# A change to a kernel

A Trainium2 kernel in Tile. Each change is traced through the code before it is run; then its result is given, and at the end why.

## The inputs

From the reference program:

~~~python
D_MODEL = 1024
BATCH = 1
SEQ = 1024
DEPTH = 4
N_MIXERS = 3
EPS = 1e-6
N_A = (DEPTH + 2) // 3
N_B = (DEPTH + 1) // 3
N_C = DEPTH // 3
HG_HEADS = 8
HG_DK = D_MODEL // HG_HEADS
HG_DV = D_MODEL // HG_HEADS
HG_CHUNK = 64
HG_IN = 4 * D_MODEL
SW_HEADS = 16
SW_KV_HEADS = 4
SW_GROUP = SW_HEADS // SW_KV_HEADS
SW_DH = 64
SW_WINDOW = 128
SW_BLOCK = 128
SW_QW = SW_HEADS * SW_DH
SW_KVW = SW_KV_HEADS * SW_DH
SW_IN = 2 * SW_QW + 2 * SW_KVW
ROPE_THETA = 10000.0
POS_OFFSET_MAX = 4096
GD_QK_HEADS = 8
GD_V_HEADS = 16
GD_DK = 128
GD_DV = 128
GD_CONV = 4
GD_CHUNK = 64
GD_QKW = GD_QK_HEADS * GD_DK
GD_VW = GD_V_HEADS * GD_DV
GD_QKV = 2 * GD_QKW + GD_VW
GD_IN = GD_QKV + GD_VW + 2 * GD_V_HEADS
kernel_name = 'hybrid_hgrn2_swa_sink_gdn_interleaved'
~~~

The reference program's inputs, by name, type and shape:

~~~text
x: float32 [1, 1024, 1024]
c: float32 [1, 1024]
positions: int32 [1, 1024]
hgrn_lb: float32 [4, 1024]
ada_w: float32 [4, 1024, 3072]
ada_b: float32 [4, 3072]
norm_g: float32 [4, 1024]
hg_in_w: float32 [2, 1024, 4096]
hg_out_w: float32 [2, 1024, 1024]
hg_onorm: float32 [2, 128]
sw_in_w: float32 [1, 1024, 2560]
sw_out_w: float32 [1, 1024, 1024]
sw_qnorm: float32 [1, 64]
sw_knorm: float32 [1, 64]
sw_sinks: float32 [1, 16]
gd_in_w: float32 [1, 1024, 6176]
gd_out_w: float32 [1, 2048, 1024]
gd_conv_w: float32 [1, 4, 4096]
gd_a_log: float32 [1, 16]
gd_dt_bias: float32 [1, 16]
gd_onorm: float32 [1, 128]
~~~

## The kernel

This version passes the check below. Parts that the changes do not touch are left out, as marked.

~~~python
import math
from contextlib import ExitStack, nullcontext
import numpy as np
import concourse.bass as bass
import concourse.tile as tile
from concourse import mybir
from concourse.masks import make_identity
from concourse._compat import with_exitstack
F32 = mybir.dt.float32
F32R = mybir.dt.float32r
BF16 = mybir.dt.bfloat16
I32 = mybir.dt.int32
# ... lines 13 to 17 left out
P = 128
T = 1024
D = 1024
KT = D // P
HT = 512
NC = HT // P
EPS = 1e-6
RSQRT_MAGIC = float(0x5F3759DF)
RAW, WB = 3, 4
NB = {"n_acc": 1, "n_sq": 2}
GB = {"k": 5, "q": 4, "kt": 4, "v": 4, "tmp": 2, "tb": 4, "of": 2, "f256": 4, "ot": 1}
SB = {"q": 2, "tmp": 4, "qhi": 2, "pth": 2, "sm": 2, "zs": 2, "of": 3}
EO, EW, EV = 60, 150, 300
PRH, PRS, PR = 150, 200, (150, 150)
# ... lines 32 to 34 left out
AO = ((2, True), (0, True), 0, D, (3, True), (1, True))
ZL = ((2, 1), (3, 0)), ((3, 1), (4, 0)), ((4, 1), (5, 0)), ((5, 1), (6, 0)), ((6, 1),), ((7, 0),), ((7, 1),), ()
def drain(g):
    for _ in g:
        pass
def chain(*gs):
    for g in gs:
        yield from g
def take(g, n):
    for _ in range(n):
        c = next(g, None)
        if c is None:
            return
        yield c
def weave(tc, *streams):
    live = [[g, tot, b, e - b, b, pr] for g, tot, b, e, pr in streams]
    while live:
        s = min(live, key=lambda x: x[4])
        if s[5]:
            with tc.high_priority(offset=s[5]):
                c = next(s[0], None)
        else:
            c = next(s[0], None)
        if c is None:
            live.remove(s)
        else:
            s[4] += c * s[3] / s[1]
class Trunk:
    def __init__(self, ctx, tc, ins):
        self.ctx, self.tc, self.nc, self.ins = ctx, tc, tc.nc, ins
        pool = lambda name, bufs=1, **k: ctx.enter_context(tc.tile_pool(name=name, bufs=bufs, **k))
        self.const = pool("const")
        self.big = pool("big")
        self.wp = pool("wp")
        self.adap = pool("adap")
        self.sm = pool("sm")
        self.ps = pool("ps", space=PSUM)
        self.np_, self.pb, self.pw, self.pe = 0, 3, 0, 0
        self.dram = pool("dram", space=bass.MemoryType.DRAM)
        self.xd = self.dram.tile([D, T], F32, name="xd")
        self.od = [self.dram.tile([D * (1 + n), T], F32, name=f"od{n}") for n in range(2)]
        self.pd = self.dram.tile([D, T], F32, name="pd")
        self.zd = self.dram.tile([2 * D, T], F32, name="zd")
        self.hhi, self.hlo = [None, None], [None, None]
# ... lines 79 to 81 left out
    def hslot(self, name):
        return self.big.tile([P, KT, HT], F32R, name=name, tag="h", bufs=4)
    def xslot(self, name, dt=F32):
        return self.big.tile([P, KT, HT], dt, name=name, tag="x", bufs=2)
    def open_x(self, hf):
        self.x[hf] = self.xslot(f"x{hf}")
    def early(self, g, pe=0):
        self.pw, self.pe = EW, pe
        with self.tc.high_priority(offset=EO):
            drain(g)
        self.pw = self.pe = 0
    def open_norm(self):
        self.nst = ExitStack()
        self.np = self.nst.enter_context(self.tc.tile_pool(name="np", bufs=1, reuse_waits="tile", side="right"))
    def spill_x(self, hf):
        sl = slice(hf * HT, (hf + 1) * HT)
        self.nc.sync.dma_start(self.xd.rearrange("(k p) t -> p k t", p=P)[:, :, sl], self.x[hf])
    def fill_x(self, hf):
        sl = slice(hf * HT, (hf + 1) * HT)
        self.open_x(hf)
        self.nc.sync.dma_start(self.x[hf], self.xd.rearrange("(k p) t -> p k t", p=P)[:, :, sl])
    def burst(self):
        return self.tc.high_priority(offset=BURST)
# ... lines 105 to 114 left out
        return self.ps.tile([P, HT], F32, name=name, tag=tag, bufs=bufs)
    def proj_ps(self, name):
        self.np_ = (self.np_ + 1) % self.pb
        return self.psum("ta" if self.np_ == 2 else "proj", name, 1 if self.np_ == 2 else 2)
    def rsqrt(self, x, n, tag, pool=None):
        nc, pool = self.nc, pool or self.sm
        y = pool.tile([P, n], F32, name="rs_y", tag=tag + "y", bufs=2)
        t = pool.tile([P, n], F32, name="rs_t", tag=tag + "t", bufs=2)
        nc.vector.tensor_scalar(y.bitcast(I32), x.bitcast(I32), -0.5, RSQRT_MAGIC, ALU.mult, ALU.add)
        for _ in range(3):
            nc.vector.scalar_tensor_tensor(t, y, -0.5, x, ALU.mult, ALU.mult)
# ... lines 126 to 137 stand in the diff
        with self.tc.high_priority(offset=self.pw):
            nc.sync.dma_start(raw, src)
            if scale is None:
                nc.scalar.copy(hi, raw)
                nc.vector.tensor_tensor(lo, raw, hi.bitcast(F32), ALU.subtract)
            else:
                nc.scalar.activation(hi, raw, AF.Copy, scale=scale)
                nc.vector.scalar_tensor_tensor(lo, raw, scale, hi.bitcast(F32), ALU.mult, ALU.subtract)
            n = self.tc.cur_priority
        self.tc.cur_priority = n + self.pw
        return hi, lo
    def load_cols(self, w, c0, scale=None):
# ... lines 150 to 155 stand in the diff
    def mm3(self, out, a, b, start, stop):
        mm = self.nc.tensor.matmul
        mm(out, a[0], b[0], start=start, stop=False)
        mm(out, a[0], b[1], start=False, stop=False)
        self.mm = mm(out, a[1], b[0], start=False, stop=stop)
    def setup(self, tmp):
        nc, const, ins = self.nc, self.const, self.ins
        self.ident = const.tile([P, P], F32, name="ident")
        make_identity(nc, self.ident)
# ... lines 165 to 167 left out
        rows = tmp.tile([96, P], F32, name="rows")
# ... lines 169 to 173 left out
        brows = tmp.tile([96, P], F32, name="brows")
        nc.sync.dma_start(brows, ins["ada_b"].rearrange("l (k p) -> (l k) p", p=P))
        self.par = const.tile([P, 96], F32, name="par")
        pt = self.psum("tr", "par_ps", 1)
        nc.tensor.transpose(pt[:, :75], rows[:75, :], self.ident[:75, :75])
        nc.tensor.transpose(pt[:, 128:224], brows, self.ident[:96, :96])
# ... lines 180 to 185 left out
        m = tmp.tile([P, 8], F32, name="lb_m")
        e = tmp.tile([P, 4, 8], F32, name="lb_e")
        s = tmp.tile([P, 8], F32, name="lb_s")
# ... lines 189 to 207 left out
    def conv_taps(self, sp):
# ... lines 209 to 211 left out
        pt = self.psum("tr", "taps_ps", 1)
        nc.tensor.transpose(pt[:, :P], rows, self.ident)
# ... lines 214 to 237 left out
    def load_x(self, sp, hf):
# ... lines 239 to 243 left out
        for c in range(NC):
            tt, ts = hf * NC + c, slice(c * P, (c + 1) * P)
            xt = sp.tile([P, D], F32, name="x_in", tag="x_in", bufs=3)
            nc.sync.dma_start(xt, x[tt * P:(tt + 1) * P, :])
            sq = sp.tile([P, D], F32, name="x_sq", tag="x_sq", bufs=1)
            nc.scalar.activation(sq, xt, AF.Square, accum_out=ssq[:, c:c + 1])
            for g in range(2):
                pt = self.proj_ps("x_ps")
                for k in range(4):
                    nc.tensor.transpose(pt[:, k * P:(k + 1) * P], xt[:, (4 * g + k) * P:(4 * g + k + 1) * P], self.ident)
                dst = self.x[hf][:, 4 * g:4 * g + 4, ts]
                src = pt.rearrange("p (k t) -> p k t", k=4)
                (nc.scalar.copy if n % 2 else nc.vector.tensor_copy)(dst, src)
                n += 1
        return ssq
# ... lines 259 to 274 stand in the diff
        pi = sp.tile([8, P], I32, name="pos_i", tag="pos_i", bufs=1)
        pf = sp.tile([8, P], F32, name="pos_f", tag="pos_f", bufs=1)
        nc.sync.dma_start(pi, ins["positions"].rearrange("o (n p) -> (o n) p", p=P))
        nc.vector.tensor_copy(pf, pi)
        pt = self.psum("tr", "pos_ps", 1)
        nc.tensor.transpose(pt[:, :8], pf, self.ident[:8, :8])
        pos = sp.tile([P, 8], F32, name="pos", tag="pos", bufs=1)
# ... lines 282 to 286 left out
        ang = tmp("ang")
        nc.vector.tensor_tensor(ang, pos[:, :, None].to_broadcast([P, 8, 32]), invf[:, None, :].to_broadcast([P, 8, 32]), ALU.mult)
        n_ = tmp("rev")
        big = 12582912.0
# ... lines 291 to 298 left out
        cs = tmp("cs")
# ... lines 300 to 307 left out
        for nm, sc in (("sw_qnorm", 0.125), ("sw_knorm", 1.0)):
# ... lines 309 to 315 left out
            for a in range(2):
                o = slice(a * 32, a * 32 + 32)
# ... lines 318 to 321 left out
            self.rope.append(self.dram.tile([P, 1024], F32, name="rope_" + nm))
            nc.gpsimd.dma_start(self.rope[-1], cs_)
    def ada_first(self, i, sp, steps):
        nc = self.nc
        w = self.ins["ada_w"][i].rearrange("(k p) n -> p k n", p=P)
        for part, pe in steps:
            wk = self.hslot("ada_w0").bitcast(F32)
# ... lines 329 to 331 left out
            if pe:
                pr = self.psum("lev", "ada_row", 2)
                for k in range(KT):
                    nc.tensor.matmul(pr[0:1, :], self.cT[:, k:k + 1], wk[:, k, :], start=k == 0, stop=k == KT - 1)
                acc = acc[0:1, :]
                nc.scalar.copy(acc, pr[0:1, :])
            else:
                for k in range(KT):
# ... lines 340 to 347 left out
    def ada(self, i, parts):
# ... lines 349 to 352 left out
        for part in parts:
            acc = self.adap.tile([P, HT], F32, name="ada_acc", tag="acc", bufs=1)
            for k in range(KT):
                wt = self.wp.tile([P, HT], F32, name="ada_w", tag="raw", bufs=RAW)
# ... lines 357 to 359 left out
            at = self.wp.tile([P, HT], F32, name="ada_t", tag="raw", bufs=RAW)
            nc.vector.transpose(at, acc)
            nc.vector.tensor_reduce(red[:, part - p0, :], at.rearrange("p (j r) -> p j r", r=32), AX.X, ALU.add)
            if part == parts[-1]:
# ... lines 364 to 366 left out
                for m in range(4):
                    ms = slice(m * 32, (m + 1) * 32)
# ... lines 369 to 372 left out
    def ada_cols(self, i, part, acc):
# ... lines 374 to 377 left out
        c0 = part * 4
        nc.vector.tensor_tensor(self.mod[:, i, c0:c0 + 4], pm[:, 0:4], self.adab[:, i * 24 + c0:i * 24 + c0 + 4], ALU.add)
        if part in (2, 3):
            self.scales(i, c0 - 8, 4)
# ... lines 382 to 388 left out
    def norm_stats(self, hf, ssq=None):
        nc = self.nc
        x = self.x[hf]
        tmp = lambda name: self.np.tile([P, HT], F32, name=name, tag=name, bufs=NB[name])
        ms = self.sm.tile([P, NC], F32, name="n_ms", tag="n_ms", bufs=2)
        if ssq is None:
            acc = tmp("n_acc")
            for k in range(KT):
                if k == 0:
                    nc.scalar.activation(acc, x[:, k, :], AF.Square)
                else:
                    sq = tmp("n_sq")
# ... lines 401 to 406 left out
        nc.vector.tensor_scalar(ms, ssq, 1.0 / D, EPS, ALU.mult, ALU.add)
# ... lines 408 to 413 left out
    def norm_apply(self, i, hf, rb):
        nc = self.nc
        x = self.x[hf]
        self.hhi[hf], self.hlo[hf] = self.hslot("hhi"), self.hslot("hlo")
        hhi, hlo = self.hhi[hf], self.hlo[hf]
        for k in range(KT):
            t = self.psum("lev", "n_t", 2)
            G, S = self.gcol[:, i, k:k + 1], self.shift(i, k)
# ... lines 422 to 425 left out
    def proj_fm(self, w, c0, evac, halves=(0, 1)):
        w = self.pre.pop(c0, None) or self.load_cols(w, c0)
        for hf in halves:
            ps = self.proj_ps("proj_ps")
# ... lines 430 to 438 left out
    def rest(self, i, w_out, ks, os, hf, scale=None):
        ws = [[self.load_w(w_out[k * P:(k + 1) * P, a * HT:(a + 1) * HT], scale) for a in range(2)] for k in ks]
# ... lines 441 to 448 left out
    def gdn(self, i, side):
        nc, ins = self.nc, self.ins
        w_in = ins["gd_in_w"][0].rearrange("(k p) n -> p k n", p=P)
        st = ExitStack()
        gp = st.enter_context(self.tc.tile_pool(name="gdn", bufs=1, reuse_waits="tile"))
        U, H, C = 8, 16, 8
        bufs = GB
# ... lines 456 to 460 left out
        raw = self.wp.tile([P, HT], F32, name="w_raw", tag="raw", bufs=RAW)[:, :KT * 32].rearrange("p (k n) -> p k n", k=KT)
# ... lines 462 to 533 left out
        def conv(dd, hf, ps, ct, out):
            xs = gp.tile([P, HT + 3], F32, name="gd_xs", tag="xs", bufs=2)
# ... lines 536 to 550 left out
            with self.tc.issue_after(last.ins):
                drain(take(self.last, self.parts))
# ... lines 553 to 566 left out
        def proj_kq(u, dd, halves=((0, 1),)):
# ... lines 568 to 602 left out
        def proj_v(u, dd):
            for a in range(2):
                def ev(hf, ps):
                    vT = tl("tb")
                    conv(dd, hf, ps, 16 + 2 * u + a, vT)
                    pt = trans(vT, "vtr_ps")
                    v = dd["v"][a, hf] = tl("v")
                    for c in range(NC):
                        cs = slice(c * P, (c + 1) * P)
                        nc.scalar.activation(v[:, cs], pt[:, cs], AF.Copy, scale=dd["ir"][:, hf * NC + c:hf * NC + c + 1])
                yield from self.proj_fm(w_in, 2 * D + (2 * u + a) * P, ev)
        def proj_z(u, dd, halves=(0, 1)):
            for a in range(2):
                def ev(hf, ps):
                    th = tl("tb")
                    nc.scalar.activation(th, ps, AF.Tanh, scale=0.5)
                    nc.vector.scalar_tensor_tensor(th, th, 1.0, ps, ALU.add, ALU.mult)
                    nc.sync.dma_start(place(self.zd, 2 * u + a, hf), th)
                yield from self.proj_fm(w_in, 4 * D + (2 * u + a) * P, ev, halves)
        def inverse(u, dd):
# ... lines 623 to 684 left out
            lo, up = slice(0, 64), slice(64, 128)
# ... lines 686 to 703 left out
            nc.scalar.copy(Z[R[1], :, 0:32], za[R[1]])
# ... lines 705 to 708 left out
            self.apart([lambda g=g, q=q: nc.tensor.matmul(z[q, g % 8, :], uv[lo, g, up], Z[lo, g, :], start=True, stop=True)
                       for n in range(8) for g, q in ((n, up), (n + 8, lo))])
            for b in (0, 1):
                nc.gpsimd.tensor_copy(uv[R[b], :, R[b]], Uc[R[b]])
            nc.scalar.copy(Z[up, 0:8], z[up])
            nc.vector.tensor_copy(Z[up, 8:16], z[lo])
            yield 2200
            z = bank("z_ps", 64)
            self.apart([lambda g=g, q=q: nc.tensor.matmul(z[q, g % 8, :], Z[up, g, :], uv[up, g, up], start=True, stop=True)
                       for n in range(8) for g, q in ((n + 8, up), (n, lo))])
            nc.scalar.copy(uv[lo, 0:8, up], z[lo])
            nc.vector.tensor_copy(uv[lo, 8:16, up], z[up])
# ... lines 721 to 739 left out
        def scan(u, dd):
            S = None
            f256 = lambda name: gp.tile([P, 256], F32, name="gd_" + name, tag="f256", bufs=bufs["f256"])
            hd = [slice(a * P, (a + 1) * P) for a in range(2)]
            for n in range(C):
# ... lines 745 to 748 left out
                cs = slice(c * P, (c + 1) * P)
                po = self.psum("o", "w_ps", 1)
                qse = None
                if S is not None:
# ... lines 753 to 757 left out
                    for a in range(2):
                        h = 2 * u + a
                        nc.vector.scalar_tensor_tensor(y[:, hd[a]], pks[:, hd[a]], col(ned, h, n), dd["v"][a, hf][:, cs], ALU.mult, ALU.add)
                        nc.scalar.activation(qse[:, hd[a]], pks[:, 256 + a * P:256 + (a + 1) * P], AF.Copy, scale=col(ed, h, n))
                wg, ws = f256("wg"), f256("ws")
                for a in range(2):
                    rhs = y[:, hd[a]] if S is not None else dd["v"][a, hf][:, cs]
                    nc.tensor.matmul(po[:, hd[a]], dd["u"][a, hf][:, cs], rhs, start=True, stop=True)
                    nc.scalar.activation(ws[:, hd[a]], po[:, hd[a]], AF.Copy, scale=col(dd["gw"], a, n))
                    yield 220
                if n < C - 1:
                    pS = self.psum("ta", "S_ps", 1)
                    nc.tensor.matmul(pS[:, 0:256], dd["kt"][hf][:, cs], ws, start=True, stop=True)
                    Sn = gp.tile([P, 256], F32, name="gd_S", tag="S", bufs=2)
                    for a in range(2):
                        if S is None:
                            nc.vector.tensor_copy(Sn[:, hd[a]], pS[:, hd[a]])
                        else:
                            nc.vector.scalar_tensor_tensor(Sn[:, hd[a]], S[:, hd[a]], col(edl, 2 * u + a, n), pS[:, hd[a]], ALU.mult, ALU.add)
                    S = Sn
                    yield 430
                for a in range(2):
                    nc.scalar.activation(wg[:, hd[a]], po[:, hd[a]], AF.Copy, scale=col(dd["gm"], a, n))
                    nc.tensor.matmul(po[:, 256 + a * P:256 + (a + 1) * P], dd["qk"][a, hf][:, cs], wg[:, hd[a]], start=True, stop=True)
                    yield 220
                if qse is not None:
# ... lines 784 to 789 left out
                if c == NC - 1:
                    yield from finish(u, dd, hf, ot, ms)
        w_out, od, on = ins["gd_out_w"][0], self.od[1], self.par[:, 74:75]
        ds = [dict() for _ in range(U)]
        self.parts = 4
        self.early(chain(proj_kq(0, ds[0], ((0,),)), proj_z(1, ds[1], (0,)), proj_z(2, ds[2], (0,))), EV)
        drain(self.last)
        self.spill_x(1)
        decays()
        drain(proj_kq(0, ds[0], ((1,),)))
        weave(self.tc, (inverse(0, ds[0]), 34300, 0, 0.85, 100),
              (chain(proj_z(0, ds[0], (1,)), proj_v(0, ds[0]), proj_z(1, ds[1], (1,)), proj_kq(1, ds[1])), 62400, 0, 1, 0))
        self.pb = 2
        for u in range(U):
            cs = [proj_z(x, ds[x], hv) for x, *hv in ZL[u]]
            tot = 10400 * sum(len(z) - 1 for z in ZL[u])
            if u + 2 < U:
                cs.append(proj_kq(u + 2, ds[u + 2]))
                tot += 20800
            if u + 1 < U:
                cs.append(proj_v(u + 1, ds[u + 1]))
                tot += 20800
            st_ = [(scan(u, ds[u]), 18000, 0, 1, PR[0])]
            if u + 1 < U:
                st_.append((inverse(u + 1, ds[u + 1]), 34300, 0, 1, PR[1]))
            else:
                self.fill_x(0)
                cs += [self.out_load(od, 0, KT, 0, gp, "tmp", 2, (self.zd, "tb", bufs["tb"])), self.out_mm(i, w_out, 0, KT, 0, on), self.out_load(od, 0, KT, 1, gp, "tmp", 2, (self.zd, "tb", bufs["tb"]))]
                tot += 41600
            weave(self.tc, *st_, (chain(*cs), tot, 0, 1, 0), (take(side, NS[2]), NS[2], 0, 1, 0))
        drain(side)
        st.close()
        st = ExitStack()
        tp = st.enter_context(self.tc.tile_pool(name="gdo", bufs=1, reuse_waits="tile"))
        self.fill_x(1)
        yield chain(self.out_mm(i, w_out, 0, KT, 1, on), self.out_load(od, KT, KT, 0, tp, "o_in", 3, (self.zd, "o_z", 3)),
                    self.out_mm(i, w_out, KT, KT, 0, on), self.out_load(od, KT, KT, 1, tp, "o_in", 3, (self.zd, "o_z", 3)))
        yield self.out_mm(i, w_out, KT, KT, 1, on)
        st.close()
        self.pb = 3
    def hgrn2(self, i, side):
        j = i // 3
        w_in = self.ins["hg_in_w"][j].rearrange("(k p) n -> p k n", p=P)
        w_out, od, on = self.ins["hg_out_w"][j], self.od[0], self.par[:, 72 + j:73 + j]
        st = ExitStack()
# ... lines 835 to 841 stand in the diff
            def ev_q(hf, ps):
                sg = tl("tmp")
                nc.scalar.activation(sg, ps, AF.Sigmoid)
                d["q", hf] = mp.tile([P, NG, 48], F32, name="hg_q", tag="q", bufs=bufs["q"])
                gr = lambda x: x.rearrange("p (g t) -> p g t", g=NG)
                nc.vector.tensor_tensor(d["q", hf][:, :, :32], gr(ps), gr(sg), ALU.mult)
            def ev_f(hf, ps):
                f, kg, qf, k0 = tl("f"), tl("kg"), tl("qf"), tl("k0")
                nc.scalar.activation(f, ps, AF.Sigmoid)
                nc.scalar.activation(k0, ps, AF.Sigmoid, scale=-1.0)
                if i:
                    om, lb = self.omlb[:, h:h + 1], self.lb[:, h:h + 1]
                    nc.vector.tensor_scalar(f, f, om, lb, ALU.mult, ALU.add)
                    nc.vector.tensor_scalar(k0, k0, om, None, ALU.mult)
                f2, k2, g2 = (x.rearrange("p (n b) -> p n b", b=2) for x in (f, k0, kg))
                nc.scalar.copy(g2[:, :, 1], k2[:, :, 1])
                nc.vector.tensor_tensor(g2[:, :, 0], k2[:, :, 0], f2[:, :, 1], ALU.mult)
                q = d["q", hf]
                qv = q[:, :, :32].rearrange("p g (n b) -> p g n b", b=2)
                fv, wv = (x.rearrange("p (g n b) -> p g n b", g=NG, b=2) for x in (f, qf))
                nc.vector.tensor_tensor(q[:, :, 32:], qv[:, :, :, 1], fv[:, :, :, 1], ALU.mult)
                nc.vector.tensor_tensor(wv[:, :, :, 0], qv[:, :, :, 0], fv[:, :, :, 0], ALU.mult)
                nc.vector.tensor_tensor(wv[:, :, :, 1], q[:, :, 32:], fv[:, :, :, 0], ALU.mult)
                d["f", hf], d["kg", hf], d["qf", hf], d["k0", hf] = f, kg, qf, k0
            def ev_z(hf, ps):
                sg = tl("tmp")
                nc.scalar.activation(sg, ps, AF.Sigmoid)
                d["zs", hf] = tl("zs")
                nc.vector.tensor_tensor(d["zs", hf], ps, sg, ALU.mult)
            for p in parts:
                yield from self.proj_fm(w_in, "qfvz".index(p) * D + h * P, {"q": ev_q, "f": ev_f, "z": ev_z}[p], halves)
# ... lines 873 to 887 stand in the diff
            h, hf, z = pend.pop()
            rows = (slice(h * P, (h + 1) * P), slice(hf * HT, (hf + 1) * HT))
            t = tl("tmp")
            nc.sync.dma_start(t, self.pd[rows])
            nc.vector.tensor_tensor(v4(z, "c b"), v4(t, "b c"), v4(z, "c b"), ALU.mult)
            nc.sync.dma_start(od[rows], z)
# ... lines 894 to 900 stand in the diff
                def products(*xks):
                    pl = self.psum("lev", "lev_ps", 2)[:, :192 * len(xks)].rearrange("p (n t) -> p n t", t=192)
                    def mm(n, c, g):
                        (x, k), gs = xks[n], slice(g * 32, (g + 1) * 32)
                        return nc.tensor.matmul(pl[gs, n, c * 48:(c + 1) * 48], k[:, c * P + g * 32:c * P + (g + 1) * 32], x[:, 4 * c + g, :], start=True, stop=True)
                    self.tied([lambda n=n, c=c, g=g: mm(n, c, g) for n in range(len(xks)) for c in range(NC) for g in range(4)])
                    return pl
                fv = f.rearrange("p (n b) -> p n b", b=2)
                F = mp.tile([P, HT // 2], F32, name="hg_F", tag="hg_F", bufs=2)
                nc.vector.tensor_tensor(F, fv[:, :, 0], fv[:, :, 1], ALU.mult)
                for l in (1, 3, 5):
                    j = 1 << l
                    nq = HT // (4 * j)
                    qv, kv = (x.rearrange("p (n b j) -> p n b j", b=4, j=j) for x in (qf, kg))
# ... lines 915 to 917 left out
                    X = mp.tile([P, NC * 7 * 32], F32, name="hg_X", tag="hg_X", bufs=bufs["X"])[:, :nq * nx * j]
                    xv = X.rearrange("p (n b j) -> p n b j", b=nx, j=j)
                    nc.scalar.copy(xv[:, :, 0:3, :], qv[:, :, 1:4, :])
                    nc.vector.tensor_tensor(xv[:, :, 3:5, :], qv[:, :, 2:4, :], bc(1, 3, 2), ALU.mult)
                    nc.vector.tensor_tensor(xv[:, :, nx - 1, :], xv[:, :, 4, :], bc(1, 2, 1)[:, :, 0, :], ALU.mult)
                    if j < 32:
                        xg = X.rearrange("p (g t) -> p g t", g=NG)
                        pl = products((xg, kg), (q, k0)) if l == 1 else products((xg, kg))
# ... lines 926 to 935 left out
                    else:
                        for g in range(4):
                            gs = slice(g * 32, (g + 1) * 32)
                            nc.gpsimd.tensor_copy(at[gs, :, gs], A[gs].rearrange("p (c t) -> p c t", c=NC))
                        pl = self.psum("lev", "lev_ps", 2).rearrange("p (c b t) -> p c b t", c=NC, t=32)
                        def mm(c, k, g, x, b):
                            return nc.tensor.matmul(pl[g * 32:(g + 1) * 32, c, b], kg[:, c * P + k * 32:c * P + (k + 1) * 32], xv[:, c, x, :], start=True, stop=True)
                        self.tied([lambda c=c, m=m: mm(c, *m) for c in range(NC) for m in (
                            (0, 3, slice(6, 7), slice(3, 4)), (0, 0, slice(0, 4, 3), slice(1, 3)),
                            (1, 1, slice(1, 5, 3), slice(2, 4)), (2, 2, slice(2, 3), slice(3, 4)))])
                        for k, g, b0, b1 in ((0, 0, 1, 3), (1, 1, 2, 4), (2, 2, 3, 4), (0, 3, 3, 4)):
                            nc.scalar.copy(at[k * 32:(k + 1) * 32, :, b0 * 32:b1 * 32], pl[g * 32:(g + 1) * 32, :, b0:b1, :].rearrange("p c b t -> p c (b t)"))
# ... lines 948 to 955 left out
                    Fn = mp.tile([P, nq], F32, name="hg_F", tag=f"hg_F{l}", bufs=2)
# ... lines 957 to 960 left out
                for c in range(NC):
                    cs = slice(c * P, (c + 1) * P)
                    nc.tensor.transpose(pt[:, cs], kg[:, cs], self.ident)
                yield 436
                kht = tl("kht")
                nc.scalar.copy(kht, pt)
                po = self.psum("o", "o_ps", 1)
                ssq = mp.tile([P, NC], F32, name="hg_ssq", tag="hg_ssq", bufs=2)
                on = tl("tmp")
                for c in range(NC):
                    cs = slice(c * P, (c + 1) * P)
                    if S is not None:
                        nc.tensor.matmul(po[:, cs], qf[:, cs], S, start=True, stop=False)
                    nc.tensor.matmul(po[:, cs], at[:, c, :], v[:, c, :], start=S is None, stop=True)
                    yield 436
# ... lines 976 to 982 stand in the diff
                            nc.vector.scalar_tensor_tensor(Sn, S, F[:, c:c + 1], pS[:, :P], ALU.mult, ALU.add)
                        S = Sn
                        yield 218
                    nc.scalar.activation(on[:, cs], po[:, cs], AF.Square, accum_out=ssq[:, c:c + 1])
                ms = mp.tile([P, NC], F32, name="hg_ms", tag="hg_ms", bufs=2)
                nc.vector.tensor_scalar(ms, ssq, 1.0 / P, EPS, ALU.mult, ALU.add)
                r = self.rsqrt(ms, NC, "hg", mp)
                if h < HA:
                    nc.vector.tensor_tensor(v4(on, "b c"), v4(po, "c b"), r[:, :, None, None].to_broadcast([P, NC, 4, 32]), ALU.mult)
                    ob = tl("tmp")
# ... lines 993 to 996 left out
                    pend.append((h, hf, d["zs", hf]))
                else:
                    nc.vector.tensor_tensor(on.rearrange("p (c t) -> p c t", c=NC), po.rearrange("p (c t) -> p c t", c=NC), r[:, :, None].to_broadcast([P, NC, P]), ALU.mult)
                    pt = self.psum("tr", "ot_ps", 1)
                    for c in range(NC):
                        cs = slice(c * P, (c + 1) * P)
                        nc.tensor.transpose(pt[:, cs], on[:, cs], self.ident)
                    yield 436
                    of = tl("tmp")
                    nc.vector.tensor_tensor(of, pt, d["zs", hf], ALU.mult)
                    ohi, olo = tl("f", F32R), tl("f", F32R)
                    nc.scalar.copy(ohi, of)
                    nc.vector.tensor_tensor(olo, of, ohi.bitcast(F32), ALU.subtract)
                    d["o", hf] = (ohi, olo)
                d["S"] = S
                yield 1
# ... lines 1013 to 1028 stand in the diff
                a = chain(self.out_load(od, 0, HA, 0, mp, "tmp", bufs["tmp"]), a, self.out_load(od, 0, HA, 1, mp, "tmp", bufs["tmp"]))
            weave(self.tc, (mix(H - 1, ds[H - 1], (hf,)), 9250, 0, SPH, PRH), (a, HA * 5200, 0, 1, 0))
            yield self.rest(i, w_out, range(HA, H), [ds[h]["o", hf] for h in range(HA, H)], hf, on)
        st.close()
    def proj_tm(self, ws, evac, tps=range(4)):
        for tp in tps:
            ps = self.proj_ps("projt_ps")
            for t2 in range(2):
                tt = 2 * tp + t2
                hf, ts = tt // 4, slice((tt % 4) * P, (tt % 4 + 1) * P)
                for k in range(KT):
                    w = ws[k // 2]
                    self.mm3(ps[:, t2 * 256:(t2 + 1) * 256], (self.hhi[hf][:, k, ts], self.hlo[hf][:, k, ts]),
                             (w[0][:, k % 2, :], w[1][:, k % 2, :]), k == 0, k == KT - 1)
# ... lines 1043 to 1048 stand in the diff
        hi, lo = self.oo[k0, hf] = self.hslot("o_hi"), self.hslot("o_lo")
        for k in range(nk):
            t = pool.tile([P, HT], F32, name="o_in", tag=tag, bufs=nb)
            nc.sync.dma_start(t, od[(k0 + k) * P:(k0 + k + 1) * P, sl])
            if gates:
                zd, ztag, znb = gates
                z = pool.tile([P, HT], F32, name="o_z", tag=ztag, bufs=znb)
                nc.sync.dma_start(z, zd[(k0 + k) * P:(k0 + k + 1) * P, sl])
# ... lines 1057 to 1059 left out
            nc.scalar.copy(hi[:, k, :], t)
            nc.vector.tensor_tensor(lo[:, k, :], t, hi[:, k, :].bitcast(F32), ALU.subtract)
            yield 1
    def out_mm(self, i, w_out, k0, nk, hf, scale=None):
        hi, lo = self.oo[k0, hf]
        wo = w_out.rearrange("(k p) n -> p k n", p=P)[:, k0:k0 + nk, :]
        for j in range(KT):
            ps = self.proj_ps("outp_ps")
            w = self.load_cols(wo, j * P, scale)
            for k in range(nk):
                a = [x[:, k % 4, :] for x in w[k // 4]]
                self.mm3(ps, a, (hi[:, k, :], lo[:, k, :]), k == 0, k == nk - 1)
# ... lines 1072 to 1074 left out
    def swa(self, i, side):
        nc, ins = self.nc, self.ins
        w_in = ins["sw_in_w"][0].rearrange("(k p) n -> p k n", p=P)
        st = ExitStack()
        sp = st.enter_context(self.tc.tile_pool(name="swa", bufs=1, reuse_waits="tile"))
        G = 4
        bufs = SB
# ... lines 1082 to 1084 left out
        for t, src in zip(tabs, self.rope):
            nc.sync.dma_start(t, src)
# ... lines 1087 to 1090 left out
        nc.vector.tensor_copy(identb, self.ident)
# ... lines 1092 to 1096 left out
        k012 = self.xslot("kst", F32R).rearrange("p (g h) t -> p g (h t)", h=2)
# ... lines 1098 to 1103 left out
        def rotate(tp, ps, cg, sg, out=None):
            p4 = ps.rearrange("p (t h d) -> p t h d", t=2, h=4)
            a, b = tl("tmp"), tl("tmp")
            a4, b4 = (x.rearrange("p (t h d) -> p t h d", t=2, h=4) for x in (a, b))
            bc = lambda tb, s: tb[:, 2 * tp:2 * tp + 2, None, s].to_broadcast([P, 2, 4, s.stop - s.start])
            nc.vector.tensor_tensor(a4, p4, bc(cg, slice(0, 64)), ALU.mult)
            nc.vector.tensor_tensor(b4[:, :, :, 0:32], p4[:, :, :, 32:64], bc(sg, slice(0, 32)), ALU.mult)
            nc.vector.tensor_tensor(b4[:, :, :, 32:64], p4[:, :, :, 0:32], bc(sg, slice(32, 64)), ALU.mult)
            out = a if out is None else out
            nc.vector.tensor_tensor(out, a, b, ALU.add)
            return out
        def sumsq(ps, out):
            sq = tl("tmp")
            nc.scalar.activation(sq, ps, AF.Square)
            nc.vector.tensor_reduce(out, sq.rearrange("p (a d) -> p a d", d=64), AX.X, ALU.add)
        ks = {}
        def ev_k(tp, ps):
            if tp % 2 == 0:
                ks["ms"] = sp.tile([P, 16], F32, name="k_ms", tag="k_ms", bufs=1)
            sumsq(ps, ks["ms"][:, (tp % 2) * 8:(tp % 2) * 8 + 8])
            ks[tp % 2] = rotate(tp, ps, cgk, sgk)
            if tp % 2 == 0:
# ... lines 1126 to 1128 left out
            for n in range(2):
                kr = ks[n].rearrange("p (a d) -> p a d", d=64)
                nc.vector.tensor_tensor(kr, kr, r[:, n * 8:n * 8 + 8, None].to_broadcast([P, 8, 64]), ALU.mult)
                for t2 in range(2):
                    pt = self.psum("tr", "kt_ps", 1)
                    for h in range(4):
                        nc.tensor.transpose(pt[:64, h * P:(h + 1) * P], kr[:, t2 * 4 + h, :], self.ident)
                    t0 = 2 * (tp - 1 + n) + t2
                    ts = slice(t0 * P, (t0 + 1) * P)
                    p4 = pt.rearrange("p (h t) -> p h t", h=4)
                    for dst, src in ((k012[:, :3, ts], p4[:64, :3]), (k3[:, ts], p4[:64, 3])):
                        nc.scalar.copy(dst[:64], src)
                        nc.vector.tensor_tensor(dst[64:], src, dst[:64].bitcast(F32), ALU.subtract)
        def ev_v(tp, ps):
            v2 = slice(2 * tp, 2 * tp + 2)
            p3 = ps.rearrange("p (t n) -> p t n", t=2)
            nc.scalar.copy(v[:, v2, :], p3)
        def proj_q(g, d, tps=range(4)):
            def ev_q(tp, ps):
                hf = tp // 2
                if tp % 2 == 0:
                    d["q"][hf] = tl("q", n=4 * 256)
                    d["ms"] = sp.tile([P, 16], F32, name="q_ms", tag="q_ms", bufs=2)
                sumsq(ps, d["ms"][:, (tp % 2) * 8:(tp % 2) * 8 + 8])
                rotate(tp, ps, cgq, sgq, d["q"][hf][:, (tp % 2) * HT:(tp % 2 + 1) * HT])
                if tp % 2 == 1:
                    nc.vector.tensor_scalar(d["ms"], d["ms"], 1.0 / 64, EPS, ALU.mult, ALU.add)
                    d["rq"][hf] = self.rsqrt(d["ms"], 16, "q", sp)
            yield from self.proj_tm(self.load_tm(w_in, g * 256), ev_q, tps)
        def proj_z(g, d):
            for m in range(2):
                def ev_z(hf, ps):
                    th = tl("tmp")
                    nc.scalar.activation(th, ps, AF.Tanh, scale=0.5)
                    if m == 0:
                        d["zs"][hf] = tl("zs", n=2 * HT).rearrange("p (m t) -> p m t", m=2)
                    nc.vector.scalar_tensor_tensor(d["zs"][hf][:, m, :], th, 1.0, ps, ALU.add, ALU.mult)
                c0 = 1536 + g * 256 + m * P
                yield from self.proj_fm(w_in, c0, ev_z)
        def mix(g, d, halves=(0, 1)):
            vg = v[:, :, g * 64:(g + 1) * 64]
            sk = sink[:, 4 * g:4 * g + 4]
            for n in range(4 * halves[0], 4 * halves[-1] + 4):
                hf, nn = n // 4, n % 4
                k0 = P if n == 0 else 0
                kb = slice((n - 1) * P + k0, (n + 1) * P)
                nk = 256 - k0
                pt = self.psum("tr", "qt_ps", 1)
                for h in range(4):
                    o = nn * 256 + h * 64
                    nc.tensor.transpose(pt[:64, h * P:(h + 1) * P], d["q"][hf][:, o:o + 64], self.ident)
                yield 436
                qhi, qlo = tl("qhi", F32R), qls[n % 2]
                nc.scalar.copy(qhi[:64], pt[:64])
                nc.scalar.copy(qhi[64:], pt[:64])
# ... lines 1184 to 1188 left out
                for hp in range(2):
                    ps = self.psum("lev", "s_ps", 2).rearrange("p (h k) -> p h k", h=2)
                    pss.append(ps)
                    for h2 in range(2):
                        hs = slice((2 * hp + h2) * P, (2 * hp + h2 + 1) * P)
                        nc.tensor.matmul(ps[:, h2, :nk], identb, band[:, k0:256], start=True, stop=False)
# ... lines 1195 to 1197 left out
                    nc.vector.tensor_reduce(m[:, 2 * hp:2 * hp + 2], ps[:, :, :nk], AX.X, ALU.max)
# ... lines 1199 to 1204 left out
                for h in range(4):
                    nc.scalar.activation(sm[:, h, :nk], pss[h // 2][:, h % 2, :nk], AF.Exp, bias=nm[:, h:h + 1], scale=rq[:, h:h + 1], accum_out=den[:, h:h + 1])
# ... lines 1207 to 1213 left out
                for b in range(nkb):
                    pt = self.psum("s", "pt_ps", 1)
                    for h in range(4):
                        nc.tensor.transpose(pt[:, h * P:(h + 1) * P], sm[:, h, b * P:(b + 1) * P], self.ident)
                    yield 436
                    ph = tl("pth")
                    nc.scalar.copy(ph, pt)
                    p4s.append(ph.rearrange("p (m a t) -> p m a t", m=2, a=2))
# ... lines 1222 to 1224 left out
                cs = slice(nn * P, (nn + 1) * P)
                if nn == 0:
                    of = tl("of", n=2 * HT).rearrange("p (m t) -> p m t", m=2)
                nc.vector.tensor_tensor(of[:, :, cs], po, d["zs"][hf][:, :, cs], ALU.mult)
                if nn == 3 and g == G - 1:
                    ohi, olo = tl("of", F32R, 2 * HT), tl("of", F32R, 2 * HT)
                    flat = of.rearrange("p m t -> p (m t)")
                    nc.scalar.copy(ohi, flat)
# ... lines 1233 to 1238 left out
        def proj_v(hf):
            return self.proj_tm(self.load_tm(w_in, 1280), ev_v, (2 * hf, 2 * hf + 1))
        ds = [dict(q=[None, None], zs=[None, None], rq=[None, None]) for _ in range(G)]
        drain(self.last)
        self.early(chain(proj_v(0), proj_q(0, ds[0], (0, 1))))
        self.spill_x(1)
        drain(proj_v(1))
        drain(self.proj_tm(self.load_tm(w_in, 1024), ev_k))
        drain(chain(proj_z(0, ds[0]), proj_q(0, ds[0], (2, 3))))
        w_out, od = ins["sw_out_w"][0], self.od[0]
        for g in range(G - 1):
            weave(self.tc, (mix(g, ds[g]), 28000, 0, 1, PRS), (chain(proj_q(g + 1, ds[g + 1]), proj_z(g + 1, ds[g + 1])), 42000, 0, 1, 0), (take(side, NS[1]), NS[1], 0, 1, 0))
        drain(side)
        KA = 2 * (G - 1)
        for hf in range(2):
            self.fill_x(hf)
        for hf in range(2):
            a = self.out_mm(i, w_out, 0, KA, hf)
            if hf == 0:
                a = chain(self.out_load(od, 0, KA, 0, sp, "tmp", SB["tmp"]), a, self.out_load(od, 0, KA, 1, sp, "tmp", SB["tmp"]))
            weave(self.tc, (mix(G - 1, ds[G - 1], (hf,)), 14000, 0, SPS, PRS), (a, KA * 5200, 0, 1, 0))
            yield self.rest(i, w_out, range(KA, KT), ds[G - 1]["o", hf], hf)
        st.close()
@with_exitstack
def trunk(ctx: ExitStack, tc: tile.TileContext, x, c, positions, hgrn_lb, ada_w, ada_b, norm_g,
          hg_in_w, hg_out_w, hg_onorm, sw_in_w, sw_out_w, sw_qnorm, sw_knorm, sw_sinks,
          gd_in_w, gd_out_w, gd_conv_w, gd_a_log, gd_dt_bias, gd_onorm, out, layers=(0, 1, 2, 3)):
# ... lines 1266 to 1271 left out
    with tc.tile_pool(name="start", bufs=1, reuse_waits="tile") as sp:
        k.setup(sp)
        rb = k.norm_stats(0, k.load_x(sp, 0))
        k.rope_tables(sp)
        for x in AO:
            if isinstance(x, tuple):
                k.ada_first(layers[0], sp, [x])
            elif layers[0] == 0:
                k.preload(hg_in_w[0], (x,))
# ... lines 1281 to 1288 stand in the diff
    for n, i in enumerate(layers):
        nxt = layers[n + 1] if n + 1 < len(layers) else None
        side = iter(())
        if n == 0:
            side = k.ada(i, (4, 5))
        if nxt is not None:
            side = chain(side, k.ada(nxt, (0, 1, 2)), k.ada(nxt, (3, 4, 5)))
        body = (k.hgrn2, k.swa, k.gdn)[i % 3](i, side)
        for hf, t in enumerate(body):
            drain(t)
            if nxt is None:
                k.store_x(out, hf)
            else:
                if hf == 0:
                    k.open_norm()
# ... lines 1304 to 1311 stand in the diff
_INS = ["x", "c", "positions", "hgrn_lb", "ada_w", "ada_b", "norm_g", "hg_in_w", "hg_out_w", "hg_onorm", "sw_in_w",
        "sw_out_w", "sw_qnorm", "sw_knorm", "sw_sinks", "gd_in_w", "gd_out_w", "gd_conv_w", "gd_a_log", "gd_dt_bias",
        "gd_onorm"]
_OUTS = [((1, 1024, 1024), "float32")]
def kernel(**inputs):
    import numpy as _np
    import concourse.bacc as _bacc
    import concourse.tile as _tile
    from concourse import mybir as _mybir
    from concourse.bass_utils import run_bass_kernel_spmd as _run
    nc = _bacc.Bacc("TRN2", target_bir_lowering=False, num_devices=1)
    arrays, args = {}, []
    for name in _INS:
        a = _np.ascontiguousarray(inputs[name])
        arrays[f"in_{name}_dram"] = a
        args.append(nc.dram_tensor(f"in_{name}_dram", a.shape, _mybir.dt.from_np(a.dtype), kind="ExternalInput").ap())
    for n, (shape, dtype) in enumerate(_OUTS):
        dt = _mybir.dt.from_np(_np.dtype(dtype))
        args.append(nc.dram_tensor(f"out_{n}_dram", shape, dt, kind="ExternalOutput").ap())
# ... lines 1331 to 1334 left out
~~~

## The check

Each version is built for the chip and then run in the instruction-level simulator with its race detector on. The run must end, and the outputs must be finite and agree with the reference within bounds. A version can fail by a data race, a semaphore race, a deadlock, NaN or inf, wrong values, a read of memory that it has not written, or a refusal by the build. The simulator fills memory that was never written with NaN and refuses most reads of bytes that still belong to an earlier tile. Tile gives a tile its slot at its first write; tiles of one tag take their slots in the order in which the code first writes them, while other ready work may be reordered; a deadlock over slots is found when the kernel is built. The race detector takes semaphore waits and drains, with what follows from them, as order. Queue order serves between TensorE's matmuls and transposes, except in the row-tile case below; on another engine it does not order a compute instruction's write after an earlier compute instruction's read, whatever the distance. It also counts as data races, when nothing orders them, two engines on one PSUM bank and 32-partition quadrant, reads included; two matmuls from different row tiles of one tiling mode into one bank and quadrant; and two Pool instructions in which different Q7 cores both read or both write the same 16 partitions, the cores being counted from each operand's start partition. A wait on an engine's compute instruction covers its earlier compute instructions. Most reads of SBUF or PSUM bytes last written under another tensor's name are refused, padding included.

## Change 1, to the kernel above

~~~diff
--- before.py
+++ after.py
@@ -126,12 +126,12 @@
             nc.vector.tensor_tensor(t, t, y, ALU.mult)
             nc.vector.scalar_tensor_tensor(y, t, 1.5, y, ALU.add, ALU.mult)
         return y
-    def load_w(self, src, scale=None):
-        nc = self.nc
+    def load_w(self, src, scale=None, pool=None):
+        nc, pool = self.nc, pool or self.wp
         shape = list(src.shape)
         raw = self.wp.tile([P, HT], F32, name="w_raw", tag="raw", bufs=RAW)
-        hi = self.wp.tile([P, HT], F32R, name="w_hi", tag="whi", bufs=WB)
-        lo = self.wp.tile([P, HT], F32R, name="w_lo", tag="wlo", bufs=WB)
+        hi = pool.tile([P, HT], F32R, name="w_hi", tag="whi", bufs=WB)
+        lo = pool.tile([P, HT], F32R, name="w_lo", tag="wlo", bufs=WB)
         raw, hi, lo = (x[:, :math.prod(shape[1:])] for x in (raw, hi, lo))
         if len(shape) == 3:
             raw, hi, lo = (x.rearrange("p (a b) -> p a b", a=shape[1]) for x in (raw, hi, lo))
@@ -150,6 +150,8 @@
         return [self.load_w(w[:, a:min(a + 4, w.shape[1]), c0:c0 + P], scale) for a in range(0, w.shape[1], 4)]
     def load_tm(self, w, c0):
         return [self.load_w(w[:, 2 * a:2 * a + 2, c0:c0 + 256]) for a in range(4)]
+    def load_wide(self, w, c0, pool):
+        return [self.load_w(w[:, k, c0:c0 + HT], None, (None, pool)[k % 2]) for k in range(KT)]
     def preload(self, w, cols):
         w = w.rearrange("(k p) n -> p k n", p=P)
         self.pre.update((c0, self.load_cols(w, c0)) for c0 in cols)
@@ -259,16 +261,16 @@
     def store_x(self, out, hf):
         nc = self.nc
         o = out.rearrange("o t d -> (o t) d")
-        with self.tc.tile_pool(name=f"out{hf}", bufs=1, reuse_waits="tile", side="right") as op:
-            for g in range(2):
-                for c in range(NC):
-                    t0 = (hf * NC + c) * P
-                    xo = op.tile([P, HT], F32, name="x_out", tag="x_out", bufs=5)
-                    pt = self.proj_ps("xo_ps")
-                    for k in range(4):
-                        nc.tensor.transpose(pt[:, k * P:(k + 1) * P], self.x[hf][:, 4 * g + k, c * P:(c + 1) * P], self.ident)
-                    (nc.scalar.copy if c % 2 else nc.vector.tensor_copy)(xo, pt)
-                    nc.sync.dma_start(o[t0:t0 + P, g * HT:(g + 1) * HT], xo)
+        for g in range(2):
+            xs = self.hslot("x_out").bitcast(F32)
+            for c in range(NC):
+                t0 = (hf * NC + c) * P
+                xo = xs[:, c, :]
+                pt = self.proj_ps("xo_ps")
+                for k in range(4):
+                    nc.tensor.transpose(pt[:, k * P:(k + 1) * P], self.x[hf][:, 4 * g + k, c * P:(c + 1) * P], self.ident)
+                (nc.scalar.copy if c % 2 else nc.vector.tensor_copy)(xo, pt)
+                nc.sync.dma_start(o[t0:t0 + P, g * HT:(g + 1) * HT], xo)
     def rope_tables(self, sp):
         nc, ins = self.nc, self.ins
         tmp = lambda name: sp.tile([P, 8, 32], F32, name="rope_" + name)
@@ -835,7 +837,7 @@
         mp = st.enter_context(self.tc.tile_pool(name=f"hg{i}", bufs=1, reuse_waits="tile"))
         nc = self.nc
         H, HA, NG = 8, 7, 4 * NC
-        bufs = {"X": 1, "q": 3, "f": 3, "kg": 3, "qf": 3, "tmp": 3, "v": 3, "zs": 4, "kht": 1, "k0": 2}
+        bufs = {"X": 1, "q": 3, "f": 2, "kg": 3, "qf": 3, "tmp": 3, "zs": 4, "kht": 1, "k0": 2}
         def tl(tag, dt=F32):
             return mp.tile([P, HT], dt, name=f"hg_{tag}", tag=tag, bufs=bufs[tag])
         def proj(h, d, parts, halves=(0, 1)):
@@ -873,15 +875,18 @@
         ats = [mp.tile([P, NC, P], F32, name=f"hg_at{n}") for n in range(2)]
         for t in ats:
             nc.gpsimd.memset(t, 0.0)
-        def proj_v(m, halves=(0, 1)):
-            ws = self.load_tm(w_in, 2 * D + 2 * m * P)
-            for hf in halves:
-                v = mp.tile([P, NC, 256], F32, name="hg_v", tag="v", bufs=bufs["v"])
-                def ev(tp, ps):
-                    nc.scalar.copy(v[:, 2 * (tp % 2):2 * (tp % 2) + 2, :], ps.rearrange("p (c n) -> p c n", c=2))
-                yield from self.proj_tm(ws, ev, (2 * hf, 2 * hf + 1))
-                for h in (2 * m, 2 * m + 1):
-                    ds[h]["v", hf] = v[:, :, (h % 2) * P:(h % 2 + 1) * P]
+        vs, v7 = [None, None], [mp.tile([P, NC, P], F32, name=f"hg_v7{n}") for n in range(2)]
+        def proj_v(m):
+            def ev(tt, ps):
+                hf, c = divmod(tt, NC)
+                if vs[hf] is None:
+                    vs[hf] = self.xslot("hg_v").rearrange("p (c a) n -> p c (a n)", a=2)
+                n = HT - m * P
+                nc.scalar.copy(vs[hf][:, c, m * HT:m * HT + n], ps[:, :n])
+                if m:
+                    nc.scalar.copy(v7[hf][:, c, :], ps[:, n:])
+            return self.proj_wide(self.load_wide(w_in, 2 * D + m * HT, mp), ev, range(2 * NC))
+        value = lambda h, hf: v7[hf] if h == H - 1 else vs[hf][:, :, h * P:(h + 1) * P]
         v4 = lambda x, o: x.rearrange(f"p ({o} r) -> p c b r", c=NC, b=4)
         pend = []
         def gate():
@@ -894,7 +899,8 @@
         def mix(h, d, halves=(0, 1)):
             S = d.get("S")
             for hf in halves:
-                q, f, kg, qf, v = (d[x, hf] for x in ("q", "f", "kg", "qf", "v"))
+                q, f, kg, qf = (d[x, hf] for x in ("q", "f", "kg", "qf"))
+                v = value(h, hf)
                 k0 = d["k0", hf]
                 at = ats[hf]
                 A = mp.tile([P, P], F32, name="hg_A", tag="hg_A", bufs=2)
@@ -976,7 +982,7 @@
                     if not (hf == 1 and c == NC - 1):
                         pS = self.psum("s", "s_ps", 1)
                         nc.tensor.matmul(pS[:, :P], kht[:, cs], v[:, c, :], start=True, stop=True)
-                        Sn = mp.tile([P, P], F32, name="hg_S", tag="hg_S", bufs=3)
+                        Sn = mp.tile([P, P], F32, name="hg_S", tag="hg_S", bufs=2)
                         if S is None:
                             nc.vector.tensor_copy(Sn, pS[:, :P])
                         else:
@@ -1013,16 +1019,21 @@
         ds = [dict() for _ in range(H)]
         drain(self.last)
         gv = proj_v(0)
-        self.early(chain(proj(0, ds[0], "qf", (0,)), take(gv, 8)))
+        self.early(chain(proj(0, ds[0], "qf", (0,)), take(gv, 16)))
+        self.spill_x(1)
         drain(chain(gv, proj(0, ds[0], "qf", (1,))))
         for h in range(H - 1):
             ns = 18 if h == 0 else NS[0]
-            if h % 2 == 0:
-                g = chain(proj(h, ds[h], "z"), proj(h + 1, ds[h + 1], "qfz"))
-            else:
-                g = chain(proj(h + 1, ds[h + 1], "qf"), proj_v((h + 1) // 2))
-            weave(self.tc, (mix(h, ds[h]), 16000, 0, 1, PRH), (g, 41600, 0, 1, 0), (take(side, ns), ns, 0, 1, 0))
+            gs = {0: [(0, "z")], 1: [], H - 2: [(h, "z"), (h + 1, "qfz")]}.get(h, [(h, "z")])
+            if h < H - 2:
+                gs.append((h + 1, "qfz" if h == 0 else "qf"))
+            g, tot = chain(*[proj(x, ds[x], p) for x, p in gs]), 10400 * sum(len(p) for _, p in gs)
+            if h == 1:
+                g, tot = chain(g, proj_v(1)), tot + 41600
+            weave(self.tc, (mix(h, ds[h]), 16000, 0, 1, PRH), (g, tot, 0, 1, 0), (take(side, ns), ns, 0, 1, 0))
         drain(side)
+        for hf in range(2):
+            self.fill_x(hf)
         for hf in range(2):
             a = self.out_mm(i, w_out, 0, HA, hf, on)
             if hf == 0:
@@ -1043,6 +1054,15 @@
                     if k % 4 == 3:
                         yield 1300
             evac(tp, ps)
+    def proj_wide(self, ws, evac, tts):
+        for tt in tts:
+            ps = self.proj_ps("projw_ps")
+            hf, ts = tt // 4, slice((tt % 4) * P, (tt % 4 + 1) * P)
+            for k in range(KT):
+                self.mm3(ps, (self.hhi[hf][:, k, ts], self.hlo[hf][:, k, ts]), ws[k], k == 0, k == KT - 1)
+                if k % 2:
+                    yield 1300
+            evac(tt, ps)
     def out_load(self, od, k0, nk, hf, pool, tag, nb, gates=None):
         nc = self.nc
         sl = slice(hf * HT, (hf + 1) * HT)
@@ -1281,8 +1301,7 @@
         drain(k.norm_apply(layers[0], 0, rb))
         k.last = k.norm_apply(layers[0], 1, k.norm_stats(1, k.load_x(sp, 1)))
         drain(k.last)
-        if layers[0] % 3:
-            k.spill_x(0)
+        k.spill_x(0)
         k.conv_taps(sp)
     k.level_masks()
     k.nst.close()
@@ -1304,8 +1323,7 @@
                 a = k.norm_apply(nxt, hf, k.norm_stats(hf))
                 if hf == 0:
                     drain(a)
-                    if nxt % 3:
-                        k.spill_x(0)
+                    k.spill_x(0)
                 else:
                     k.last = a
                     k.nst.close()
~~~

### Trace

1. Hunks in order.
 - load_w gains `pool`. Tags whi/wlo (WB=4) may live in wp or the given pool; raw stays in wp (RAW=3).
 - load_wide loads 8 tiles [P,512], with k even in wp and k odd in the given pool.
 - store_x stages output in "h" slots (bufs 4) instead of its own right-side pool.
 - hgrn2 bufs: "f" goes from 3 to 2 and "v" is dropped.
 - proj_v(m) is rewritten, with values kept in two "x" slots (vs) and v7 tiles; `value` replaces `d["v"]`.
 - hg_S goes from 3 to 2.
 - The hgrn2 driver changes: take 16, spill_x(1), new g chains, fill_x for both halves.
 - proj_wide is added, with one PSUM tile per token tile.
 - spill_x(0) becomes unconditional in both places.

2. store_x. `xs = self.hslot("x_out").bitcast(F32)` has shape [P,8,512], and c=0..3 writes `xs[:, c, :]`. Each slice is written by one copy and then read by a DMA. The "h" tag has 4 slots, and the last layer's hhi/hlo and o_hi/o_lo are released once their matmuls finish. Each DMA reads only the slice that the copy before it has written whole, so no unwritten byte is read.

3. vs shape and x slots. `rearrange("p (c a) n -> p c (a n)", a=2)` on [P,8,512] gives [P,4,1024].
 - m=0: n=512, columns 0:512, heads 0 to 3.
 - m=1: n=384, columns 512:896, heads 4 to 6; `ps[:, 384:]` is 128 wide and goes to v7, head 7.
 - Columns 896:1024 are never written, but `value(6)` reads 768:896 and h=7 reads v7.
 - Tag x order is x0, x1, vs0, vs1, x0', x1'. x0 is spilled before the body. vs[1] is created at tt=4. take(gv,16) stops at the yield of tt=3, k=7, because each tt yields at k=1,3,5,7. So vs[1] comes after spill_x(1).
 - fill_x comes after mix(6), the last reader of vs, and mix(7) reads v7 only. The order agrees.

4. proj_wide's operands. `self.hhi[hf][:, k, ts]` is [P,128] stationary and ws[k] is [P,512] moving. The output is [P,512] F32, exactly one 2 KiB bank. start is at k=0 and stop at k=7, within one group per bank. This is legal: the Trainium skill's PSUM page allows at most 512 fp32 columns per matmul.

5. f with two slots. Order at h=7 is f(7,0), f(7,1), ohi0, olo0. olo0 needs the slot of f(7,1), whose printed later reader is `F = f·f` at the start of mix(7, hf=1). That op needs f and an hg_F slot and does not need olo0. Other readers may lie in left-out lines, so the printed code shows no cycle here.

6. hg_S with two slots. Sn reads S, so two tiles are live. The next Sn needs the S before, whose readers (the po matmul and the update) precede it. This closes.

7. When do the wide loads take place? proj_v now ends in `return self.proj_wide(self.load_wide(w_in, 2 * D + m * HT, mp), ev, range(2 * NC))`. It has no yield of its own, so the argument `load_wide(...)` runs at the call. The old proj_v was a generator and loaded only when first advanced. The new one emits 8 raw DMAs, 8 hi and 8 lo writes at the call: k=0,2,4,6 in wp and 1,3,5,7 in mp. That is all 4 whi and all 4 wlo slots of wp. Every ws[k] is used in every tt, so the wp tiles are released only after tt=7.

8. Layer 0, first call. `gv = proj_v(0)` comes before `proj(0, ds[0], "qf", (0,))`. Does q need a wp slot behind the wide tiles? AO contains 0 and D, so preload has put columns 0 and D in `self.pre`, holding 2+2 wp slots. proj_fm does `self.pre.pop(c0, None)` for c0=0 and c0=D and allocates nothing. The wide wp tiles wait for the preloaded ones, and those are freed by q/f half-0 matmuls that need nothing from the wide load. `proj(0, "qf", (1,))` loads after gv is drained. This call goes through.

9. Layer 0, loop.
 - h=0: gs = [(0,"z"),(1,"qfz")], tot 41600. Four narrow column loads run, two wp slots each, with no wide load outstanding.
 - h=1: `gs` is [], then (2,"qf") is appended. g is a chain over a lazy generator. Then `g, tot = chain(g, proj_v(1)), tot + 41600` evaluates proj_v(1) before weave advances anything.

   Code order on tag whi in wp is therefore wide k=0,2,4,6, then the q columns of head 2 (two tiles), then the f columns (two tiles). The chain's matmuls come in the opposite order: first proj(2,"q"), then "f", then wide tt=0..7.

10. Can the wide matmuls run ahead and free the slots? They need PSUM from proj_ps, and with pb=3 the rotation is two tiles of "proj" and one of "ta". proj(2,"qf") asks for four such tiles (q half 0, q half 1, f half 0, f half 1) ahead of wide tt=0. Any four consecutive trips of the rotation hit both tags, so each tag has an unwritten q or f tile queued before the first wide tile. Tiles of one tag are first written in code order, so no wide matmul can open its PSUM tile before q's matmuls write theirs.

11. The loop of waits at h=1:
 - q's first matmul needs its w_hi.
 - That w_hi needs the wp slot of wide k=0.
 - That slot is released after the tt=7 matmul on ws[0].
 - tt=0 to 7 need PSUM tiles behind q's in the same tags.

   Those PSUM tiles wait on q's first matmul, so the cycle is closed. High priority on mix and the side stream of ada (which uses "raw", not whi) free nothing in it. Head 2's columns cannot come from `self.pre`, since AO holds only 0 and D.

12. Layer 3 repeats it at the first call: no printed preload exists for `hg_in_w[1]`, so `gv = proj_v(0)` fills wp before `proj(0, "qf", (0,))` loads. It is the same cycle, met later.

13. Space in mp. Added are 8 tiles of 2 KiB (16 KiB) and v7 (4 KiB). Removed are v (12 KiB), one f (2 KiB) and one S (0.5 KiB). Net is +5.5 KiB, and the total cannot be formed from printed lines. A refusal for space is possible but not shown.

14. Weighing. Values, shapes, x-slot order and the spills hold on the printed lines. The fault is eager loading in proj_v: four wp weight slots are pinned by tiles whose matmuls stand behind matmuls needing those slots. It depends on no timing and is met first in layer 0 at h=1. The forecast is that the build reports a deadlock over slots, with a space refusal the lesser alternative.

Verdict before the run: it deadlocks (chance of passing: 5 in 100).

### Result

The version deadlocked.

~~~text
DeadlockException: Deadlock detected!
Tile x0_5671 (needed by I-5672, InstDMACopy from kernel.py::102) is waiting for a slot of tag 'x' of pool 'big' (bufs=2); all of that tag's slots are held by hg_v_739, hg_v_845.
Tile w_hi_1820 (needed by I-1823, InstTensorCopy from kernel.py::141) is waiting for a slot of tag 'whi' of pool 'wp' (bufs=4); all of that tag's slots are held by w_hi_1727, w_hi_1739, w_hi_1751, w_hi_1763.
Tile s_ps_2083 (needed by I-2084, InstMatmult from kernel.py::984) is waiting for a slot of tag 's' of pool 'ps' (bufs=1); all of that tag's slots are held by s_ps_2064.
Tile hg_S_2066 (needed by I-2067, InstTensorScalarPtr from kernel.py::989) is waiting for a slot of tag 'hg_S' (without tag= or offset=, a tile's tag is its name) of pool 'hg0' (bufs=2); all of that tag's slots are held by hg_S_2013, hg_S_2032.
Tile hg_kht_2315 (needed by I-2316, InstTensorCopy from kernel.py::972) is waiting for a slot of tag 'kht' of pool 'hg0' (bufs=1); all of that tag's slots are held by hg_kht_1999.
Tile w_raw_1986 (needed by I-1989, InstDMACopy from kernel.py::139) is waiting for a slot of tag 'raw' of pool 'wp' (bufs=3); all of that tag's slots are held by w_raw_1819, w_raw_1825, w_raw_1980.
If the tiles on a line above must be live at the same time, raise bufs= for their tag or give some of them another tag.
  line 1349, in kernel: with _tile.TileContext(nc) as tc:
~~~

## Trying a fix

Steps 7 and 9 to 11 found this. w_hi_1820 waits for w_hi_1727, 1739, 1751 and 1763, the four wide `wp` tiles loaded by the eager `return self.proj_wide(self.load_wide(...))` ahead of the q weights. The x0, raw, kht, hg_S and s_ps lines are likely knock-on waits.

~~~diff
--- before.py
+++ after.py
@@ -886,5 +886,5 @@
                 if m:
                     nc.scalar.copy(v7[hf][:, c, :], ps[:, n:])
-            return self.proj_wide(self.load_wide(w_in, 2 * D + m * HT, mp), ev, range(2 * NC))
+            yield from self.proj_wide(self.load_wide(w_in, 2 * D + m * HT, mp), ev, range(2 * NC))
         value = lambda h, hf: v7[hf] if h == H - 1 else vs[hf][:, :, h * P:(h + 1) * P]
         v4 = lambda x, o: x.rearrange(f"p ({o} r) -> p c b r", c=NC, b=4)
~~~

As a generator, `proj_v` loads only when its turn in the chain comes, after q and f of head 2 at h=1 and after q and f half 0 in layer 3. Weight order then equals matmul order, so the wide tiles pin nothing that an earlier matmul needs. The 16 yields taken are unchanged. Risks left are the unprinted space total and a hidden slot wait around the two `f` slots; a pass is the likelier outcome. Chance of passing: 77 in 100.

The patched version passed the check.

The pass confirms that loading at the first advance removes the slot cycle, and that space and the two `f` slots suffice for the build; the patched version was not run on a chip. The patch cures the fault for the check and gives up nothing of the change, except that the wide loads are written later. That the other waits were knock-on was a guess, and their disappearance fits it. The `proj_v` of `swa` also loads at the call, but it stands first in its chain or is drained alone, so it needs no mending.

## Why change 1 failed

The rule that decides is the checker's stated one: tiles of one tag are first written in the order in which the code writes them, so a load emitted early takes its slots ahead of work whose matmuls come first. Before the change `proj_v` held `yield from` and so was a generator. Its `load_tm` ran only when the chain reached it, behind the q and f loads.

On a chip. The build stops while the instructions are being ordered, so no program exists and nothing reaches a chip.

The trace in hindsight. The deciding steps 7 and 9 to 11 hold. The pass of the patched version settles step 13's space doubt and step 6: two `hg_S` slots suffice, although the message lists that tag. It also clears step 5's two `f` slots, which rested partly on left-out lines. Step 12's layer 3 cycle was not reached, since the build stopped in pool `hg0`, and it rests on no preload standing in left-out lines; the patched version does not have it.

To carry over. When a helper that allocates tiles changes from a generator to a plain function returning one, check where its arguments are evaluated: here loads moved ahead of earlier work in the chain that needs the same tag's slots.
